# A change to a kernel

A Trainium2 kernel in raw Bass. Each change is traced through the code before it is run; then its result is given, and at the end why.

## The inputs

From the reference program:

~~~python
D_MODEL = 1024
BATCH = 1
SEQ = 512
DEPTH = 2
HEAD_DIM = 64
N_GROUP_HEADS = 4
GROUP_WIDTH = N_GROUP_HEADS * HEAD_DIM
MIX_WIDTH = 4 * GROUP_WIDTH
MLA_Q_RANK = 256
MLA_KV_RANK = 128
MLA_NOPE = 64
MLA_ROPE = 32
MLA_V = 64
SWA_KV_HEADS = 2
SWA_WINDOW = 128
IDX_HEADS = 8
IDX_DIM = 32
DSA_TOPK = 256
FOX_HEADS = 4
D_FF = 4 * D_MODEL
ROPE_THETA = 10000.0
Q_BLOCK = 128
EPS = 1e-6
IN_SPLITS = (
    MLA_Q_RANK, MLA_KV_RANK, MLA_ROPE,
    GROUP_WIDTH, SWA_KV_HEADS * HEAD_DIM, SWA_KV_HEADS * HEAD_DIM,
    GROUP_WIDTH, GROUP_WIDTH, GROUP_WIDTH, IDX_HEADS * IDX_DIM, IDX_DIM, IDX_HEADS,
    GROUP_WIDTH, GROUP_WIDTH, GROUP_WIDTH, FOX_HEADS,
)
IN_WIDTH = sum(IN_SPLITS)
DEPTH_2 = 1
HEADS_PER_GROUP = 8
ATTN_GROUPS = ((128, 1), (512, 4), (2048, 16))
N_GROUPS = len(ATTN_GROUPS)
N_ATTN_HEADS = N_GROUPS * HEADS_PER_GROUP
ATTN_WIDTH = HEADS_PER_GROUP * HEAD_DIM
QKV_WIDTH = N_GROUPS * 3 * ATTN_WIDTH
BLOCK = 128
POOL_WINDOWS = (2, 4, 8, 16)
def setup_inputs(seed=0):
    out = dict(first_inputs(seed))
    for name, value in second_inputs(seed + 1).items():
        if name != "x":
            out[name + "_2"] = value
    return out
def setup_inputs(seed=0):
    import zlib
    import numpy as np
    out = dict(_drawn_inputs(seed))
    spreads = {}
    factors = {'mla_q_norm': 8.0,
     'mla_kv_norm': 6.039,
     'swa_sinks': 8.0,
     'fox_b_f': 2.867,
     'norm_g_2': 3.683,
     'b_ada_2': 8.0,
     'pool_scale_2': 3.308}
    for name, (base, spread) in spreads.items():
        noise = np.random.default_rng([zlib.crc32(name.encode()), seed]).standard_normal(out[name].shape)
        drawn = base * np.exp(spread * noise) if base else spread * noise
        out[name] = __import__('jax').numpy.asarray(drawn.astype(out[name].dtype))
    for name, factor in factors.items():
        out[name] = (out[name] * factor).astype(out[name].dtype)
    return out
~~~

## The kernel

This version passes the check below. Parts that the changes do not touch are left out, as marked.

~~~python
from contextlib import ExitStack
import itertools
import math
import numpy as np
import concourse.bass as bass
from concourse import mybir
F32 = mybir.dt.float32
F32R = mybir.dt.float32r
BF16 = mybir.dt.bfloat16
ALU = mybir.AluOpType
ACT = mybir.ActivationFunctionType
AX = mybir.AxisListType
P = 128
D_MODEL = 1024
SEQ = 512
DEPTH = 2
TT = SEQ // P
KT = D_MODEL // P
D_FF = 4 * D_MODEL
# ... lines 20 to 39 left out
HALF_K = KT // 2
# ... lines 41 to 44 left out
PROJ_JOBS = 6
OUT_JOB = PROJ_JOBS
FFN_JOB = OUT_JOB + 2
FFN_GROUPS = 4
UP_JOBS = 2
# ... lines 50 to 61 stand in the diff
    order = [("U", 0, n) for n in range(4)]
    for g in range(FFN_GROUPS):
        more = g + 1 < FFN_GROUPS
# ... lines 65 to 71 stand in the diff
FFN_AT = {piece: n for n, piece in enumerate(FFN_ORDER)}
LAYER_HALVES = 2 * len(FFN_ORDER)
LAYER_PRODUCTS = FFN_GROUPS * NP
LAYER_UPS = 4 * FFN_GROUPS
assert len(FFN_ORDER) % 2 == 0
# ... lines 77 to 90 left out
def number_turns():
    qk, pt, taker = {}, {}, []
    def add(places, key, who):
        places[key] = len(taker)
        taker.append(who)
# ... lines 96 to 122 left out
SIDE = ([("L",)] + [("U", t) for t in range(TT)] + [("K",)]
# ... lines 124 to 127 left out
def units(n):
    return {"L": ("st", "s"), "U": ("s", "s"), "K": ("st", "s"), "P": ("to", "t"), "F": ("s", ""), "M": ("s", "s")}[SIDE[n][0]]
def number_units(odd):
    at = {}
# ... lines 132 to 174 left out
    before = np.where(j > i, 0.0, NEG)
# ... lines 176 to 194 left out
COL_GP = COL_GA + D_MODEL
# ... lines 196 to 201 left out
UNIT0 = DEPTH * LAYER_UNITS
PIECE0 = DEPTH * LAYER_PIECES
TR0 = DEPTH * LAYER_TR
SM2_POOL = 0
SC0 = DEPTH * LAYER_SC
OV0 = DEPTH * LAYER_OV
# ... lines 208 to 256 left out
ROLES = ("B11", "B12", "B22", "B21", "T2")
def next_roles(at):
    return {"B11": at["B12"], "B12": at["B22"], "B22": at["B21"], "B21": at["T2"], "T2": at["B11"]}
def raw_places():
    orders, roles = [list(range(RAW_SLOTS))], []
    for l in range(DEPTH):
        s = orders[-1]
        at = dict(zip(ROLES, (MORE_RAW, s[0], s[1], s[2], s[3])))
        for g in range(FFN_GROUPS):
            roles.append(at)
            at = next_roles(at)
        at = roles[-1]
        orders.append([at["T2"], at["B12"], at["B11"], at["B21"]])
# ... lines 270 to 273 left out
def role_slot(l, g, role):
    return RAW_ROLES[FFN_GROUPS * l + g][role]
def up_slot(l, g, n):
    return RAW_ORDER[l][n] if g == 0 else role_slot(l, g - 1, ("T2", "B12", "T2", "B11")[n])
def product_slot(l, g, p):
    role = PRODUCTS[p][1]
    return role_slot(l, g, {"T3": "B12", "T1": "B11", "T4": "B21"}.get(role, role))
def ffn_loads(l):
    order = [("U", 0, n) for n in range(4)] + [("B", 0, role) for role in ROLES[:4]]
    for g in range(1, FFN_GROUPS):
        order += [("U", g, n) for n in range(4)] + [("B", g, role) for role in ROLES[:4]]
    return order
def load_slot(l, what):
    kind, g, n = what
    return up_slot(l, g, n) if kind == "U" else role_slot(l, g, n)
def count_loads():
    counts, at = [0] * (RAW_SLOTS + 1), {}
    def add(key, slot, parts=1):
        counts[slot] += 16 * parts
        at[key] = counts[slot]
    for l in range(DEPTH):
# ... lines 295 to 298 left out
    for c in range(TOTAL_PIECES - PIECE0):
        add((DEPTH, c), raw_slot(DEPTH, c))
# ... lines 301 to 307 left out
        self.eng, self.sem, self.n = eng, sem, 0
# ... lines 309 to 318 left out
        self.nc, self.at = nc, at
    def place(self, name, shape, dt=F32):
        t = self.nc.alloc_sbuf_tensor_at(name, shape, dt, offset=self.at)
        self.at += -(-(2 if dt == BF16 else 4) * math.prod(shape[1:]) // 32) * 32
        return t
    def align(self):
        self.at = -(-self.at // LINE) * LINE
def build(nc, A, out):
    ctx = ExitStack()
    with ctx:
        def sem(name):
            return ctx.enter_context(nc.semaphore(name))
# ... lines 331 to 352 left out
        c_col = base.place("c_col", [P, KT])
# ... lines 354 to 357 left out
        X = base.place("X", [P, TT, D_MODEL])
# ... lines 359 to 362 left out
        room = Room(nc, hT_at)
        h_hi, h_lo = room.place("h_hi", [P, KT, SEQ], F32R), room.place("h_lo", [P, KT, SEQ], F32R)
        free_at = room.at
        room = Room(nc, hT_at)
# ... lines 367 to 370 left out
        room = Room(nc, free_at)
# ... lines 372 to 407 left out
        room = Room(nc, xn_at)
        junk = room.place("junk", [P, TT, D_MODEL])
        def block_tile(where, name, dt):
            return where.place(name, [P, HALF_K, SEQ // 2], dt)
        room = Room(nc, free_at)
# ... lines 413 to 416 left out
        low_of["A11_kept"], low_of["S1"], low_of["S4"], low_of["A22"] = (
            block_tile(again_low, n, F32R) for n in ("a11_kept", "s1_low", "s4_low", "a22_low"))
        sum_of = {"A11": hidden[:, 0], "A21": hidden[:, 1], "S1": hidden[:, 1], "A12": hidden[:, 2], "S4": hidden[:, 2],
                  "A22": hidden[:, 3]}
        low_of["A12"] = block_tile(room, "a12_low", F32R)
        xn2_at = room.at
        high_of = {"A12": block_tile(room, "a12_high", F32R)}
        low_of["A11"] = block_tile(room, "a11_low", F32R)
        high_of["S2"] = block_tile(room, "s2_high", F32R)
        low_at = room.at
        low_of["S2"] = block_tile(room, "s2_low", F32R)
        s2_end = room.at
        sum_of["S2"] = block_tile(Room(nc, low_at), "s2_sum", F32)
        low_of["S3"] = block_tile(room, "s3_low", F32R)
        sum_of["S3"] = block_tile(Room(nc, s2_end), "s3_sum", F32)
        high_of["S3"] = block_tile(room, "s3_high", F32R)
        high_of["A11"] = high_of["S4"] = block_tile(room, "a11_high", F32R)
        high_of["S1"], high_of["A22"] = block_tile(room, "s1_high", F32R), block_tile(room, "a22_high", F32R)
# ... lines 435 to 444 stand in the diff
        room = Room(nc, xn2_at)
        xn2 = room.place("xn2", [P, TT, D_MODEL])
        h_full = room.place("h_full", [P, 2, SEQ])
        last_at = room.at
        room = Room(nc, free_at)
# ... lines 450 to 460 left out
        def again(at, name, dt=F32, shape=(P, 4, SEQ)):
# ... lines 462 to 472 left out
        room = Room(nc, last_at)
        gate_row, gain_row = room.place("gate_row", [P, D_MODEL]), room.place("gain_row", [P, D_MODEL])
# ... lines 475 to 513 left out
        sum_made = {n: sem(f"{n.lower()}_made") for n in ("T1", "T2", "T3", "T4", "S1", "S2", "S3", "S4")}
        act_high = {a: sem(f"{a.lower()}_high_ready") for a, _ in PRODUCTS}
        act_low = {a: sem(f"{a.lower()}_low_ready") for a, _ in PRODUCTS}
        squared, bank_summed, sum_taken, half_spent = (
            sem(n) for n in ("squared", "bank_summed", "sum_taken", "half_spent"))
        dve_step = sem("dve_step")
        b2_loaded, gain2_loaded = sem("b2_loaded"), sem("gain2_loaded")
# ... lines 521 to 527 stand in the diff
        x_scaled, hot_loaded, pool_w_loaded = sem("x_scaled"), sem("hot_loaded"), sem("pool_w_loaded")
        mod_ready, full_ready, neg2_ready, prob2_ready = (
            sem(n) for n in ("mod_ready", "full_ready", "neg2_ready", "prob2_ready"))
        combine_max, combine_exp = sem("combine_max"), sem("combine_exp")
        even2_filled, odd2_filled, even2_taken, odd2_taken = (
# ... lines 533 to 537 left out
        def product_no(l, g, p):
            return l * LAYER_PRODUCTS + NP * g + p
        def blocks_upto(a, l, g):
            return (l * FFN_GROUPS + g) * (1 if a in WHOLE else 2)
        def piece_source(l, piece):
            kind, g, n = piece
            return raw_at(up_slot(l, g, n) if kind == "U" else product_slot(l, g, n))
        def wait_source(eng, l, piece, hh):
            kind, g, n = piece
            if kind == "U":
                eng.wait_ge(raw_loaded[up_slot(l, g, n)], LOADED[l, piece])
            elif PRODUCTS[n][1][0] == "T":
                eng.wait_ge(sum_made[PRODUCTS[n][1]], 2 * (l * FFN_GROUPS + g) + hh + 1)
            else:
                role = PRODUCTS[n][1]
# ... lines 553 to 555 left out
        def wait_up_split(eng, l, g, n, hh=1):
            eng.wait_ge(ups_low, 2 * (l * LAYER_UPS + 4 * g + n) + hh + 1)
        def wait_product_split(eng, l, g, p, hh=1):
# ... lines 559 to 561 left out
        def wait_taken(eng, l, g, p, r=1):
            eng.wait_ge(sum_taken, 2 * product_no(l, g, p) + r + 1)
        def wait_raw_free(sp, l, slot_c):
            g = FFN_GROUPS - 1
            if slot_c == 0:
                wait_product_split(sp, l, g, P_S2)
                sp.wait_ge(sum_made["T1"], 2 * (l * FFN_GROUPS + g) + 2)
                sp.wait_ge(sum_made["T4"], 2 * (l * FFN_GROUPS + g) + 2)
            else:
                wait_product_split(sp, l, g, (None, P_S3, P_S1, P_A22)[slot_c])
        def weights2(job, half):
            if job < U_JOB:
                g, s = B2_GROUPS[(job - QKV) // 3], (job - QKV) % 3
                w, c0, k0 = A["w_in_2"], COL_QKV + (3 * g + s) * D_ATTN, half * HALF_K
            elif job < BRANCH:
                c0 = {Z_JOB: COL_Z, U_JOB: COL_U, ZP_JOB: COL_ZP, GATE_JOBS: COL_GA, GATE_JOBS + 1: COL_GA + 512,
                      GATE_JOBS + 2: COL_GP, GATE_JOBS + 3: COL_GP + 512}[job]
                w, k0 = A["w_in_2"], half * HALF_K
            elif job < OUT2:
                w, c0, k0 = A["w_pool_br_2"] if half else A["w_attn_br_2"], 512 * (job - BRANCH), 0
            else:
                w, c0, k0 = A["w_out_2"], 512 * (job - OUT2), half * HALF_K
# ... lines 584 to 587 left out
        def second_params(sp):
            sp.wait_ge(tr_drained, TR0 + PAIR_CREDIT)
            column = lambda v: v.rearrange("(k p) -> p k", p=P)
            for dst, src in (
                (gain_row[:], A["final_norm"].unsqueeze(0).broadcast_to([P, D_MODEL])),
                (norm_col[:], column(A["norm_g_2"][0, :])),
                (mod_b[:], column(A["b_ada_2"][0, 0:2 * D_MODEL])),
                (gate_row[:], A["b_ada_2"][0:1, 2 * D_MODEL:3 * D_MODEL].broadcast_to([P, D_MODEL])),
                (pool_gain[:], column(A["pool_scale_2"][0, :])),
                (inv_count[:], c_count[:, :, :]),
            ):
                sp.dma_start(dst, src, allow_slow_non_contiguous=True).then_inc(b2_loaded, 16)
        def second_loads(sp):
            for job in range(OUT2 + 2):
                for half in range(2):
                    c = 2 * job + half
                    if c < RAW_SLOTS:
                        wait_raw_free(sp, DEPTH - 1, c)
                    else:
                        sp.wait_ge(low_ready, PIECE0 + c + 1)
                    s = raw_slot(DEPTH, c)
                    sp.dma_start(raw[:, s], weights2(job, half)).then_inc(raw_loaded[s], 16)
                if job == QKV + 1:
# ... lines 611 to 616 left out
                    sp.dma_start(pool_w, A["pool_w_2"][0].rearrange("g c e -> c g e")).then_inc(pool_w_loaded, 16)
                    sp.wait_ge(x_scaled, 1)
                    sp.dma_start(gain_row[:], A["final_g_2"].unsqueeze(0).broadcast_to([P, D_MODEL])
# ... lines 620 to 658 left out
        def second_scalar(act, last_piece):
            def ahead(job, half):
                c = 2 * (job + 1) + half
                s = raw_slot(DEPTH, c)
                if job + 1 < OUT2 + 1:
                    act.wait_ge(raw_loaded[s], LOADED[DEPTH, c])
# ... lines 665 to 670 left out
                else:
                    act.wait_ge(half_used, DEPTH * LAYER_JOBS + job + 1 - (2 if job >= OUT2 else 0))
                act.activation(w_hi[:, c % SPLIT_SLOTS], raw[:, s], ACT.Copy).then_inc(high_ready, 1)
            second_squares(act, 6, 8)
            act.wait_ge(var_ready, DEPTH + 1)
# ... lines 676 to 760 left out
            for j in range(2):
                at = slice(512 * j, 512 * j + 512)
                for t in range(TT):
                    act.wait_ge(x_added, TT * j + t + 1)
                    act.activation(xn2[:, t, at], X[:, t, at], ACT.Square, scale=D_MODEL ** -0.5,
                                   accum_out=halves[:, j, 0, t:t + 1]).then_inc(half_squared, 1)
                    if j:
                        if t:
                            left_half(t - 1)
                        act.wait_ge(var_ready, DEPTH + 1 + t + 1)
                        act.activation(std[:, t:t + 1], var[:, t:t + 1], ACT.Sqrt).then_inc(std_ready, 1)
            left_half(TT - 1)
        def second_vector(dve, step, root, normal_rows):
# ... lines 774 to 777 left out
            def scaled_row(t):
                dve.wait_ge(std_ready, DEPTH + 1 + t + 1)
# ... lines 780 to 785 left out
                dve.scalar_tensor_tensor(X[:, t, 512:D_MODEL], X[:, t, 512:D_MODEL], r, gain_row[:, 512:D_MODEL],
                                         ALU.mult, ALU.mult).then_inc(out_ready, 1)
            def gate_weights():
                for half in range(2):
                    c = 2 * (OUT2 + 1) + half
                    s = raw_slot(DEPTH, c)
                    dve.wait_ge(raw_loaded[s], LOADED[DEPTH, c])
                    gate = gate_row[:, 512:D_MODEL].unsqueeze(1).broadcast_to([P, HALF_K, 512])
# ... lines 794 to 800 left out
            dve.engine_nop().then_inc(var_ready, 1)
            dve.wait_ge(std_ready, DEPTH + 1)
# ... lines 803 to 938 left out
            dve.engine_nop().then_inc(split_ready, 1)
# ... lines 940 to 976 left out
        def second_tensor(pe, three, product, in_rows, in_columns, turn):
# ... lines 978 to 981 left out
            pe.wait_ge(ada_ready, 1)
            pe.wait_ge(bank_drained, UNIT0 + UNITS_CREDIT)
            for k in range(2 * KT):
                ins = pe.matmul(G[:, 1, k:k + 1], ada_sum[:, P * k:P * k + P], ones[:, 0:1], start=True, stop=True)
            ins.then_inc(mod_filled, 1)
            for n in range(2):
                at = slice(2 * D_MODEL + 512 * n, 2 * D_MODEL + 512 * n + 512)
                ins = pe.matmul(G[:, 2 + n, :], ones, ada_sum[:, at], start=True, stop=True)
# ... lines 990 to 1105 left out
        def head_rows(p, what, e, t):
# ... lines 1107 to 1109 left out
            if g == "A":
# ... lines 1111 to 1113 left out
        def head_width(p):
            return {"D": FOX_K, "A": MLA_QK, "C": P}[PAIRS[p][0]]
# ... lines 1116 to 1119 left out
        def score_scale(p):
            return (MLA_QK if PAIRS[p][0] == "A" else HD) ** -0.5
# ... lines 1122 to 1128 left out
        def mixed(g, n):
            return {"D": mixT_da, "A": mixT_da, "B": mixT_bc, "C": mixT_bc}[g][:, n + (2 if g in "AC" else 0), :]
# ... lines 1131 to 1139 left out
        def _(sp):
# ... lines 1141 to 1147 left out
            for l in range(DEPTH):
                number = l * LAYER_PIECES
                for c in range(FIRST_GROUP_PIECE):
# ... lines 1151 to 1155 left out
                    if job < PROJ_JOBS:
                        at = 0
                        for c0, c1 in PROJ_PARTS[job]:
                            sp.dma_start(raw[:, slot, :, at:at + c1 - c0], cols(A["w_in"], l, half, c0, c1)
                                         ).then_inc(raw_loaded[slot], 16)
                            at += c1 - c0
                    else:
                        n0 = 512 * (job - OUT_JOB)
                        sp.dma_start(raw[:, slot], cols(A["w_out"], l, half, n0, n0 + 512)
                                     ).then_inc(raw_loaded[slot], 16)
                    if c == 0 and l == 0:
                        for t in range(TT):
                            sp.dma_start(X[:, t, :], A["x"][0, P * t:P * t + P, :]).then_inc(x_loaded[t], 16)
# ... lines 1169 to 1172 left out
                    if c == 1 and l:
                        sp.wait_ge(tr_drained, l * LAYER_TR + PAIR_CREDIT)
                        sp.dma_start(gain1[:], A["norm1"][l].rearrange("(k p) -> p k", p=P), allow_slow_non_contiguous=True
                                     ).then_inc(gain1_loaded, 16)
                    if c == (1 if l else 3):
                        for dst, src in (
                            (gain2[:], A["norm2"][bass.ds(l, 1), :].rearrange("l (k p) -> p (l k)", p=P)),
                            (q_gain[:], A["mla_q_norm"][bass.ds(l, 1), :].rearrange("l (k p) -> p (l k)", p=P)),
                            (kv_gain[:], A["mla_kv_norm"][bass.ds(l, 1), :].rearrange("l (k p) -> p (l k)", p=P)),
                            (sinks[:], A["swa_sinks"][bass.ds(l, 1), :].broadcast_to([P, HEADS])),
                            (gate_bias[:], A["fox_b_f"][bass.ds(l, 1), :].broadcast_to([P, HEADS])),
                        ):
                            sp.dma_start(dst, src, allow_slow_non_contiguous=True).then_inc(params_loaded, 16)
                    if c == 3 and l == 0:
                        sp.dma_start(hot[0:NUM_BUCKETS + 1], c_hot[:, :, :]).then_inc(hot_loaded, 16)
                        sp.dma_start(rel_row[0:NUM_BUCKETS, :], A["rel_bias_2"]).then_inc(hot_loaded, 16)
                        sp.dma_start(c_col[:], A["c_2"][0, :].rearrange("(k p) -> p k", p=P),
                                     allow_slow_non_contiguous=True).then_inc(c_loaded, 16)
# ... lines 1191 to 1197 left out
                    if c == 7:
                        sp.dma_start(w_uq[:], A["mla_w_uq"][bass.ds(l, 1), :, :].rearrange("l (k p) n -> p (l k) n", p=P)
                                     ).then_inc(mla_w_loaded, 16)
                        sp.dma_start(w_ukv[:], A["mla_w_ukv"][bass.ds(l, 1), :, :].rearrange("l p n -> p (l n)")
                                     ).then_inc(mla_w_loaded, 16)
                def load_up(g, n):
                    j, half = n // 2, n % 2
                    kh = slice(half * HALF_K, (half + 1) * HALF_K)
                    n0 = D_MODEL * g + 512 * j
                    slot = up_slot(l, g, n)
                    sp.dma_start(raw_at(slot), A["w_up"][l].rearrange("(k p) n -> p k n", p=P)[:, kh, n0:n0 + 512]
                                 ).then_inc(raw_loaded[slot], 16)
                def load_down(g, role):
                    rows = D_MODEL * g + 512 * (role in ("B21", "B22"))
                    n0 = 512 * (role in ("B11", "B21"))
                    slot = role_slot(l, g, role)
                    sp.dma_start(raw_at(slot), A["w_down"][l, rows:rows + 512, n0:n0 + 512].rearrange("(k p) n -> p k n", p=P)
                                 ).then_inc(raw_loaded[slot], 16)
                def load_modulation(count):
# ... lines 1217 to 1248 stand in the diff
                    wait_up_split(sp, l, g, 0)
# ... lines 1250 to 1266 stand in the diff
            pool.sem_inc(low_ready, RAW_SLOTS)
            def split_low(l, number, c, n=512):
                pool.wait_ge(high_ready, number + 1)
                for k in range(0, HALF_K, 2):
                    part = slice(k, k + 2)
# ... lines 1272 to 1285 left out
            for l in range(DEPTH):
# ... lines 1287 to 1295 left out
                def up_low(g, n):
                    f = FFN_AT["U", g, n]
# ... lines 1298 to 1302 left out
                def weights_sum(g, name, minuend, place, t2_half):
                    for hh in range(2):
                        part = slice(2 * hh, 2 * hh + 2)
                        pool.wait_ge(sum_made["T2"], t2_half + hh + 1)
                        pool.tensor_tensor(raw_at(place)[:, part], raw_at(minuend)[:, part],
                                           raw_at(role_slot(l, g, "T2"))[:, part], ALU.subtract).then_inc(sum_made[name], 1)
                for g in range(FFN_GROUPS):
                    t2_half = 2 * (l * FFN_GROUPS + g)
# ... lines 1311 to 1313 left out
                    wait_product_split(pool, l, g, P_A11)
                    weights_sum(g, "T1", role_slot(l, g, "B22"), role_slot(l, g, "B11"), t2_half)
                    wait_product_split(pool, l, g, P_A12)
                    weights_sum(g, "T4", role_slot(l, g, "B21"), role_slot(l, g, "B21"), t2_half)
                    if g + 1 < FFN_GROUPS:
                        for n in range(4):
                            up_low(g + 1, n)
            with pool.Fori(0, (TOTAL_PIECES - PIECE0) // RAW_SLOTS) as i:
                for c in range(RAW_SLOTS):
                    split_low(DEPTH, i * RAW_SLOTS + (PIECE0 + c), c)
        @block.scalar
        def _(act):
            def split_high(l, c, jobs_before, n=512):
                s = raw_slot(l, c)
                act.wait_ge(raw_loaded[s], LOADED[l, c])
                if l and c < 2:
                    wait_summed(act, l - 1, FFN_GROUPS - 1, (P_S4, P_A22)[c])
# ... lines 1331 to 1335 left out
            def square_sum(t, first=0, end=D_MODEL, to=sumsq):
# ... lines 1337 to 1345 left out
            act.dma_start(gain1[:], A["norm1"][0].rearrange("(k p) -> p k", p=P), allow_slow_non_contiguous=True
# ... lines 1347 to 1353 left out
            for l in range(DEPTH):
# ... lines 1355 to 1357 left out
                def ahead(job, half):
                    if job == OUT_JOB + 1:
                        weight_high(half)
                        return
                    split_high(l, 2 * (job + 1) + half, jobs + (job + 1), A_W if job == JOB_IDX else 512)
                def weight_half(f, hh):
                    part = slice(2 * hh, 2 * hh + 2)
                    wait_source(act, l, FFN_ORDER[f], hh)
                    if f < 2:
                        if f:
                            act.wait_ge(bank_filled, unit + TT * FFN_JOB)
                        else:
                            act.wait_ge(half_used, jobs + FFN_JOB)
                    else:
                        kind, g, n = FFN_ORDER[f - 2]
                        if kind == "P" and hh == 0:
                            act.wait_ge(half_spent, product_no(l, g, n) + 1)
                        elif kind == "P":
                            wait_summed(act, l, g, n)
                        elif n % 2 == 0:
                            act.wait_ge(half_used, jobs + FFN_JOB + UP_JOBS * g + n // 2 + 1)
                        else:
                            act.wait_ge(bank_filled, unit + TT * (FFN_JOB + UP_JOBS * g + n // 2 + 1))
                    act.activation(w_hi[:, f % SPLIT_SLOTS, part], piece_source(l, FFN_ORDER[f])[:, part], ACT.Copy
                                   ).then_inc(ffn_high, 1)
                def weight_high(f):
                    for hh in range(2):
                        weight_half(f, hh)
# ... lines 1386 to 1436 left out
                def start(n):
# ... lines 1438 to 1448 left out
                    elif kind == "U":
# ... lines 1450 to 1494 left out
                else:
                    high_T(gain1, tr + TR_NORM1, 0, HALF_K)
                    last_piece()
                    wait_taken(act, l - 1, FFN_GROUPS - 1, P_A22)
                    for t in range(TT):
                        high_T(gain1, tr + TR_NORM1, HALF_K + t, HALF_K + t + 1)
                        ins = square_sum(t, 512, D_MODEL)
# ... lines 1502 to 1581 left out
                def up_tile(g, j, t):
                    no = TT * (FFN_JOB + UP_JOBS * g + j) + t + 1
                    act.wait_ge(bank_filled, unit + no)
                    tile = hidden[:, 2 * j:2 * j + 2, t, :]
                    act.activation(tile, G[:, t, :].rearrange("p (h n) -> p h n", h=2), ACT.Relu).then_inc(bank_drained, 1)
                    act.wait_ge(bank_drained, unit + no + UNITS_CREDIT)
                    act.activation(tile, tile, ACT.Square).then_inc(squared, 1)
                def block_high(g, a, hh=None):
                    part = slice(0, HALF_K) if hh is None else slice(2 * hh, 2 * hh + 2)
                    if a[0] == "S":
                        act.wait_ge(sum_made[a], blocks_upto(a, l, g) + (hh or 0) + 1)
                    else:
                        tiles = TT * (2 * (l * FFN_GROUPS + g) + (a != "A11"))
                        act.wait_ge(squared, tiles + (HALF_K if hh is None else 2 * hh + 2))
                    if a == "S4":
                        wait_summed(act, l, g, P_A11)
                    if a == "A11" and g:
                        wait_summed(act, l, g - 1, P_S4)
                    act.activation(high_of[a][:, part], sum_of[a][:, part], ACT.Copy).then_inc(act_high[a], 1)
                def products_high(g):
                    at = lambda p: FFN_AT["P", g, p]
                    more, last = g + 1 < FFN_GROUPS, l == DEPTH - 1
# ... lines 1604 to 1631 stand in the diff
                    weight_high(at(P_A22))
# ... lines 1633 to 1639 stand in the diff
                    if last:
                        act.activation(std[:], inv_square[:], ACT.Sqrt).then_inc(tables_warm, 1)
                        act.wait_ge(tables_warm, 2)
                        second_squares(act, 4, 6)
                    else:
                        wait_taken(act, l, g, P_S4)
# ... lines 1646 to 1649 left out
                def first_blocks_high(g):
                    for a in ("A11", "S3"):
                        for hh in range(2):
                            block_high(g, a, hh)
                def second_blocks_high(g):
                    weight_high(FFN_AT["P", g, P_A11])
                    for t in range(2):
                        up_tile(g, 1, t)
                    block_high(g, "A12", 0)
                    up_tile(g, 1, 2)
                    block_high(g, "S2", 0)
                weight_high(FFN_AT["U", 0, 2])
                for t in range(TT):
                    up_tile(0, 0, t)
                weight_high(FFN_AT["U", 0, 3])
                first_blocks_high(0)
                second_blocks_high(0)
                for g in range(FFN_GROUPS):
                    products_high(g)
                def last_piece(l=l):
                    split_high(l + 1, 1, 0, 512 if l == DEPTH - 1 else IDX_W)
            second_scalar(act, last_piece)
        @block.vector
        def _(dve):
# ... lines 1674 to 1684 left out
            def mean_squares(norm_no):
# ... lines 1686 to 1688 left out
                return dve.tensor_scalar(var[:], sumsq[:], 1.0 / D_MODEL, EPS, ALU.mult, ALU.add)
# ... lines 1690 to 1718 left out
            for l in range(DEPTH):
# ... lines 1720 to 1730 left out
                dve.engine_nop().then_inc(rstd_ready, 1)
# ... lines 1732 to 1745 left out
                def top_rounds(count=None):
# ... lines 1747 to 1751 left out
                    for r in itertools.islice(rounds, count):
                        top_round(1 + r // ROUNDS, r % ROUNDS)
                        if r % ROUNDS == ROUNDS - 1:
                            mark(1 + r // ROUNDS)
                            if r // ROUNDS:
                                dve.engine_nop().then_inc(heads_ready, 1)
# ... lines 1758 to 1769 left out
                def latent_scales():
# ... lines 1771 to 1774 left out
                    dve.engine_nop().then_inc(m_rstd_ready, 1)
# ... lines 1776 to 1789 left out
                def chores(n, output):
                    if n < NS and SIDE[n][0] == "U":
# ... lines 1792 to 1794 left out
                    if n == AT["K",] - 1:
                        stored(JOB_B)
                        rotate(rows_b[:, :, 0:384].rearrange("p t (h d) -> p t h d", h=6), rope64, 6, 32)
                        dve.engine_nop().then_inc(window_ready, 1)
# ... lines 1799 to 1817 left out
                def start(n):
# ... lines 1819 to 1834 left out
                    elif kind == "U":
# ... lines 1836 to 1885 left out
                for n in range(AT["M",]):
                    if n and "t" in units(n - 1)[0]:
                        take_more(n - 1)
                    if n == AT["U", 0]:
# ... lines 1890 to 1900 left out
                dve.engine_nop().then_inc(heads_ready, 1)
# ... lines 1902 to 1966 left out
                step.restart()
                last = l == DEPTH - 1
                ada_parts = iter(range(ADA_PARTS))
                def add_modulation(count):
                    if not last:
# ... lines 1972 to 1979 stand in the diff
                def wait_made(name, g, hh):
                    dve.wait_ge(sum_made[name], blocks_upto(name, l, g) + hh + 1)
                def block_sum(g, name, first, second, op, hh):
                    part = slice(0, HALF_K) if hh is None else slice(2 * hh, 2 * hh + 2)
                    return dve.tensor_tensor(sum_of[name][:, part], sum_of[first][:, part], sum_of[second][:, part], op)
                def sum_s3(g, hh):
                    squares_ready(g, 0, hh)
                    block_sum(g, "S3", "A11", "A21", ALU.subtract, hh).then_inc(sum_made["S3"], 1)
                def sums_s1_s2(g, hh):
                    squares_ready(g, 1, hh)
                    step.done(block_sum(g, "S1", "A21", "A22", ALU.add, hh))
                    ins = block_sum(g, "S2", "S1", "A11", ALU.subtract, hh)
                    ins.then_inc(sum_made["S2"], 1)
                    if hh:
                        dve.engine_nop().then_inc(sum_made["S1"], 1)
                def sum_s4(g):
                    wait_made("S2", g, 1)
                    dve.wait_ge(act_low["A12"], blocks_upto("A12", l, g) + 2)
                    block_sum(g, "S4", "A12", "S2", ALU.subtract, None).then_inc(sum_made["S4"], 1)
                    dve.wait_ge(sum_made["S4"], l * FFN_GROUPS + g + 1)
                def block_low(g, a, hh=None):
                    part = slice(0, HALF_K) if hh is None else slice(2 * hh, 2 * hh + 2)
                    dve.wait_ge(act_high[a], blocks_upto(a, l, g) + (hh or 0) + 1)
                    dve.tensor_tensor(low_of[a][:, part], sum_of[a][:, part], high_of[a][:, part].bitcast(F32), ALU.subtract
                                      ).then_inc(act_low[a], 1)
                def weight_low(g, p, hh):
                    f = FFN_AT["P", g, p]
                    part = slice(2 * hh, 2 * hh + 2)
                    dve.wait_ge(ffn_high, l * LAYER_HALVES + 2 * f + hh + 1)
                    dve.tensor_tensor(w_lo[:, f % SPLIT_SLOTS, part], raw_at(product_slot(l, g, p))[:, part],
                                      w_hi[:, f % SPLIT_SLOTS, part].bitcast(F32), ALU.subtract).then_inc(downs_low, 1)
                def sum_t3(g):
                    wait_loaded(dve, l, g, "B12")
                    wait_loaded(dve, l, g, "B22")
                    to, other = (raw_at(role_slot(l, g, role)) for role in ("B12", "B22"))
                    for hh in range(2):
                        part = slice(2 * hh, 2 * hh + 2)
                        dve.tensor_tensor(to[:, part], other[:, part], to[:, part], ALU.subtract).then_inc(sum_made["T3"], 1)
                def sum_t2(g):
                    wait_loaded(dve, l, g, "B11")
                    wait_up_split(dve, l, g, 3)
                    to, a, b = (raw_at(role_slot(l, g, role)) for role in ("T2", "B12", "B11"))
                    for hh in range(2):
                        part = slice(2 * hh, 2 * hh + 2)
                        dve.wait_ge(sum_made["T3"], 2 * (l * FFN_GROUPS + g) + hh + 1)
                        dve.tensor_tensor(to[:, part], a[:, part], b[:, part], ALU.add).then_inc(sum_made["T2"], 1)
                def take_sum(g, p, r):
                    tokens, half, before = GOES_TO[p]
                    wait_summed(dve, l, g, p, r)
                    if before is not None:
                        wait_taken(dve, l, g, before, r)
# ... lines 2031 to 2037 stand in the diff
                        wait_taken(dve, l, g, p, r)
                        dve.tensor_tensor(xn2[:, t, at], X[:, t, at], gain_row[:, at], ALU.mult).then_inc(scaled_ready, 1)
                def before_products(g):
                    weight_low(g, P_A11, 0)
                    weight_low(g, P_A11, 1)
                    sums_s1_s2(g, 0)
                    block_low(g, "A12", 0)
                def group(g):
                    more = g + 1 < FFN_GROUPS
# ... lines 2047 to 2105 stand in the diff
                        for hh in range(2):
                            block_low(g, a, hh)
# ... lines 2108 to 2122 stand in the diff
                step.restart()
            second_vector(dve, step, inverse_root, normal_rows)
        @block.tensor
        def _(pe):
            def three(dst, a_hi, a_lo, b_hi, b_lo, first, last, more=False):
                pe.matmul(dst, a_hi, b_hi, start=first, stop=False, skip_group_check=more)
                pe.matmul(dst, a_hi, b_lo, start=False, stop=False, skip_group_check=more)
                return pe.matmul(dst, a_lo, b_hi, start=False, stop=last, skip_group_check=more)
            def product(unit, number, operands, n=512, inputs_ready=None, between=None, hosted=None, tile_ready=None):
                for half in range(2):
# ... lines 2133 to 2136 left out
                    order = [(n % TT, n // TT) if by_k else (n // HALF_K, n % HALF_K) for n in range(TT * HALF_K)]
                    for pos, (t, kk) in enumerate(order):
# ... lines 2139 to 2188 left out
            for l in range(DEPTH):
# ... lines 2190 to 2240 left out
                def start(n):
# ... lines 2242 to 2260 left out
                    elif kind == "U":
# ... lines 2262 to 2320 left out
                else:
                    for k in range(HALF_K):
                        wait_taken(pe, l - 1, FFN_GROUPS - 1, P_S4 if k < 2 else P_A22, 1 if k < 2 else k - 2)
                        turn_rows(tr + TR_NORM1, x_columns, k, k + 1)
                product(unit + TT * JOB_IDX, number + 2 * JOB_IDX, in_rows(h_hi, h_lo, IDX_W), IDX_W,
                        tile_ready=lambda k: pe.wait_ge(tr_drained, tr + (TR_NORM1 + k + 1 + PAIR_CREDIT)),
                        hosted=half_turned(tr + TR_NORM1, lambda: wait_taken(pe, l - 1, FFN_GROUPS - 1, P_A22) if l else None))
# ... lines 2328 to 2426 left out
                def up_half(g, n):
# ... lines 2428 to 2431 left out
                    order = [(n % TT, n // TT) if first else (n // HALF_K, n % HALF_K) for n in range(TT * HALF_K)]
# ... lines 2433 to 2481 left out
def kernel(**inputs):
# ... lines 2483 to 2492 left out
    for i, (shape, dtype) in enumerate(_OUTS):
        dt = _mybir.dt.from_np(_np.dtype(dtype))
        outs.append(nc.dram_tensor(f"out_{i}_dram", shape, dt, kind="ExternalOutput").ap())
# ... lines 2496 to 2499 left out
~~~

## The check

Each version is built for the chip and then run in the instruction-level simulator with its race detector on. The run must end, and the outputs must be finite and agree with the reference within bounds. A version can fail by a data race, a semaphore race, a deadlock, NaN or inf, wrong values, a read of memory that it has not written, or a refusal by the build. The simulator fills memory that was never written with NaN and refuses most reads of bytes that still belong to an earlier tile.

## Change 1, to the kernel above

~~~diff
--- before.py
+++ after.py
@@ -50,12 +50,12 @@
 LAYER_JOBS = FFN_JOB + FFN_GROUPS * UP_JOBS
 LAYER_UNITS = TT * LAYER_JOBS
 LAYER_PIECES = 2 * FFN_JOB
-PRODUCTS = (("A11", "B11"), ("A12", "B21"), ("S2", "T2"), ("S3", "T3"), ("S1", "T1"), ("S4", "B22"), ("A22", "T4"))
+PRODUCTS = (("A11", "B11"), ("A12", "B21"), ("S2", "T2"), ("S1", "T1"), ("S3", "T3"), ("S4", "B22"), ("A22", "T4"))
 NP = len(PRODUCTS)
-P_A11, P_A12, P_S2, P_S3, P_S1, P_S4, P_A22 = range(NP)
-LONG_BANK = (True, False, True, True, False, False, True)
-READ_BEFORE = (P_A22, P_S4, P_A11, P_S2, P_A12, P_S1, P_S3)
-GOES_TO = ((0, 1, None), (0, 1, P_A11), (0, 0, None), (1, 0, None), (1, 0, P_S3), (0, 0, P_S2), (1, 1, None))
+P_A11, P_A12, P_S2, P_S1, P_S3, P_S4, P_A22 = range(NP)
+LONG_BANK = (True, False, True, False, True, False, True)
+READ_BEFORE = (P_A22, P_S4, P_A11, P_A12, P_S2, P_S1, P_S3)
+GOES_TO = ((0, 1, None), (0, 1, P_A11), (0, 0, None), (1, 0, None), (1, 0, P_S1), (0, 0, P_S2), (1, 1, None))
 CONTINUES = (P_S2, P_S3, P_A22, P_S4)
 WHOLE = ("S1", "S4", "A22")
 def ffn_pieces():
@@ -65,7 +65,7 @@
         for p in range(NP):
             order.append(("P", g, p))
             if more:
-                order += {P_S3: [("U", g + 1, 0)], P_S1: [("U", g + 1, 1)],
+                order += {P_S3: [("U", g + 1, 0)], P_S4: [("U", g + 1, 1)],
                           P_A22: [("U", g + 1, 2), ("U", g + 1, 3)]}.get(p, [])
     return order
 FFN_ORDER = ffn_pieces()
@@ -435,10 +435,11 @@
         raw_more = room.place("raw_more", [P, HALF_K, 512])
         ffn_end = room.at
         junk_left = Room(nc, ffn_end).place("junk_left", [P, TT, 512])
-        w_ada = room.place("w_ada", [P, D_MODEL])
+        w_ada = [room.place("w_ada0", [P, D_MODEL])]
         room.align()
         ada_sum = room.place("ada_sum", [P, 3 * D_MODEL])
         ada_end = room.at
+        w_ada.append(room.place("w_ada1", [P, D_MODEL]))
         relu = Room(nc, hidden_at).place("relu", [P, 2, SEQ])
         def raw_at(slot):
             return raw_more[:] if slot == MORE_RAW else raw[:, slot]
@@ -521,7 +522,8 @@
         rel_ready, line_filled, line_ready, line_saved = (
             sem(n) for n in ("rel_ready", "line_filled", "line_ready", "line_saved"))
         skew_saved, bias_loaded = sem("skew_saved"), sem("bias_loaded")
-        c_loaded, ada_loaded, ada_free, ada_ready = (sem(n) for n in ("c_loaded", "ada_loaded", "ada_free", "ada_ready"))
+        c_loaded, ada_free, ada_ready = (sem(n) for n in ("c_loaded", "ada_free", "ada_ready"))
+        ada_loaded = [sem(f"ada_loaded{i}") for i in range(2)]
         mod_filled, mod_taken, scaled_ready = sem("mod_filled"), sem("mod_taken"), sem("scaled_ready")
         half_squared, xn2_ready = sem("half_squared"), sem("xn2_ready")
         x_added, gated, tail_rooted, left_ready = sem("x_added"), sem("gated"), sem("tail_rooted"), sem("left_ready")
@@ -1217,32 +1219,32 @@
                     if l < DEPTH - 1:
                         return
                     for n in itertools.islice(ada_parts, count):
-                        sp.wait_ge(ada_free, n + 1)
                         k, at = n // 3, D_MODEL * (n % 3)
-                        sp.dma_start(w_ada[:], A["w_ada_2"][0, P * k:P * k + P, at:at + D_MODEL]).then_inc(ada_loaded, 16)
+                        if n >= 2:
+                            sp.wait_ge(ada_free, n - 1)
+                        sp.dma_start(w_ada[n % 2][:], A["w_ada_2"][0, P * k:P * k + P, at:at + D_MODEL]).then_inc(ada_loaded[n % 2], 16)
                 ada_parts = iter(range(ADA_PARTS))
                 for n in range(4):
                     slot_free(number + FIRST_GROUP_PIECE + n + 1)
                     load_up(0, n)
                 sp.wait_ge(mix_split, (l + 1) * KT)
                 load_down(0, "B11")
-                load_modulation(1)
+                load_modulation(2)
                 wait_up_split(sp, l, 0, 0)
                 load_down(0, "B12")
                 wait_up_split(sp, l, 0, 1)
                 load_down(0, "B22")
-                if l == DEPTH - 1:
-                    second_params(sp)
                 load_modulation(2)
                 wait_up_split(sp, l, 0, 2)
                 load_down(0, "B21")
-                load_modulation(4)
+                load_modulation(3)
                 for g in range(1, FFN_GROUPS):
                     sums = 2 * (l * FFN_GROUPS + g)
                     wait_product_split(sp, l, g - 1, P_S2)
                     sp.wait_ge(sum_made["T1"], sums)
                     sp.wait_ge(sum_made["T4"], sums)
                     load_up(g, 0)
+                    load_modulation(1)
                     wait_product_split(sp, l, g - 1, P_S3)
                     load_up(g, 1)
                     load_modulation(1)
@@ -1250,17 +1252,21 @@
                     load_up(g, 2)
                     wait_product_split(sp, l, g - 1, P_S1)
                     load_up(g, 3)
-                    load_modulation(3)
-                    wait_up_split(sp, l, g, 1)
-                    load_down(g, "B11")
                     wait_product_split(sp, l, g - 1, P_S4)
                     load_down(g, "B12")
                     load_modulation(1)
+                    wait_up_split(sp, l, g, 1)
+                    load_down(g, "B11")
+                    load_modulation(1)
                     wait_product_split(sp, l, g - 1, P_A22)
                     load_down(g, "B22")
+                    load_modulation(1)
                     wait_up_split(sp, l, g, 2)
                     load_down(g, "B21")
                     load_modulation(1)
+                if l == DEPTH - 1:
+                    sp.wait_ge(ada_ready, 1)
+                    second_params(sp)
             second_loads(sp)
         @block.gpsimd
         def _(pool):
@@ -1604,28 +1610,29 @@
                     up_tile(g, 1, 3)
                     weight_half(at(P_A12), 0)
                     block_high(g, "A12", 1)
+                    block_high(g, "S2", 1)
                     weight_half(at(P_A12), 1)
-                    block_high(g, "S2", 1)
                     weight_high(at(P_S2))
+                    block_high(g, "S1")
+                    weight_high(at(P_S1))
                     block_high(g, "A22")
-                    block_high(g, "S1")
-                    weight_high(at(P_S3))
+                    weight_half(at(P_S3), 0)
                     block_high(g, "S4")
+                    weight_half(at(P_S3), 1)
                     if more:
                         up = lambda n: FFN_AT["U", g + 1, n]
                         weight_high(up(0))
-                        weight_high(at(P_S1))
+                        weight_high(at(P_S4))
                         weight_high(up(1))
-                        weight_high(at(P_S4))
-                        for t in range(TT):
+                        weight_high(at(P_A22))
+                        for t in range(3):
                             up_tile(g + 1, 0, t)
-                        weight_high(at(P_A22))
                         weight_high(up(2))
+                        up_tile(g + 1, 0, 3)
                         first_blocks_high(g + 1)
                         weight_high(up(3))
                         second_blocks_high(g + 1)
                         return
-                    weight_high(at(P_S1))
                     if last:
                         second_squares(act, 0, 2)
                     weight_high(at(P_S4))
@@ -1633,7 +1640,7 @@
                     if last:
                         second_squares(act, 2, 4)
                     else:
-                        wait_taken(act, l, g, P_S1)
+                        wait_taken(act, l, g, P_S3)
                         for t in (2, 3):
                             left_square(t)
                     split_high(l + 1, 0, 0, 512 if last else IDX_W)
@@ -1972,8 +1979,8 @@
                         return
                     for n in itertools.islice(ada_parts, count):
                         k, at = n // 3, slice(D_MODEL * (n % 3), D_MODEL * (n % 3) + D_MODEL)
-                        dve.wait_ge(ada_loaded, 16 * (n + 1))
-                        dve.scalar_tensor_tensor(ada_sum[:, at], w_ada[:], c_col[:, k:k + 1], ada_sum[:, at], ALU.mult,
+                        dve.wait_ge(ada_loaded[n % 2], 16 * (n // 2 + 1))
+                        dve.scalar_tensor_tensor(ada_sum[:, at], w_ada[n % 2][:], c_col[:, k:k + 1], ada_sum[:, at], ALU.mult,
                                                  ALU.add).then_inc(ada_free if n < ADA_PARTS - 1 else ada_ready, 1)
                 def squares_ready(g, j, hh):
                     dve.wait_ge(squared, TT * (2 * (l * FFN_GROUPS + g) + j) + 2 * hh + 2)
@@ -2031,7 +2038,7 @@
                     t, at = 2 * tokens + r, slice(512 * half, 512 * half + 512)
                     dve.scalar_tensor_tensor(X[:, t, at], S[:, 2 * LONG_BANK[p] + r, :], inv_square[:, t:t + 1], X[:, t, at],
                                              ALU.mult, ALU.add).then_inc(sum_taken, 1)
-                    if last and g == FFN_GROUPS - 1 and p in (P_A12, P_S1, P_S4, P_A22):
+                    if last and g == FFN_GROUPS - 1 and p in (P_A12, P_S3, P_S4, P_A22):
                         if p == P_A12 and r == 0:
                             dve.wait_ge(b2_loaded, 6 * 16)
                             wait_summed(dve, l, g, p)
@@ -2047,59 +2054,51 @@
                     sums_s1_s2(g, 1)
                     weight_low(g, P_A12, 0)
                     block_low(g, "A12", 1)
+                    sum_s4(g)
+                    block_low(g, "S2", 0)
+                    block_low(g, "S2", 1)
                     weight_low(g, P_A12, 1)
+                    weight_low(g, P_S2, 0)
                     take_sum(g, P_A11, 0)
-                    sum_s4(g)
+                    weight_low(g, P_S2, 1)
                     take_sum(g, P_A11, 1)
-                    block_low(g, "S2", 0)
-                    weight_low(g, P_S2, 0)
-                    block_low(g, "S2", 1)
-                    weight_low(g, P_S2, 1)
+                    block_low(g, "S1")
+                    weight_low(g, P_S1, 0)
                     take_sum(g, P_A12, 0)
+                    weight_low(g, P_S1, 1)
+                    take_sum(g, P_A12, 1)
+                    take_sum(g, P_S2, 0)
+                    take_sum(g, P_S2, 1)
                     weight_low(g, P_S3, 0)
-                    take_sum(g, P_A12, 1)
                     weight_low(g, P_S3, 1)
+                    block_low(g, "S4")
                     block_low(g, "A22")
                     if more:
                         add_modulation(1)
-                    block_low(g, "S1")
-                    block_low(g, "S4")
-                    take_sum(g, P_S2, 0)
-                    if not more:
-                        weight_low(g, P_S1, 0)
-                    take_sum(g, P_S2, 1)
-                    if not more:
-                        weight_low(g, P_S1, 1)
+                    take_sum(g, P_S1, 0)
+                    take_sum(g, P_S1, 1)
+                    weight_low(g, P_S4, 0)
                     take_sum(g, P_S3, 0)
-                    weight_low(g, P_S4 if not more else P_S1, 0)
                     take_sum(g, P_S3, 1)
-                    weight_low(g, P_S4 if not more else P_S1, 1)
+                    weight_low(g, P_S4, 1)
                     if more:
-                        add_modulation(3)
-                        weight_low(g, P_S4, 0)
-                    take_sum(g, P_S1, 0)
-                    if not more:
-                        weight_low(g, P_A22, 0)
-                    take_sum(g, P_S1, 1)
-                    if not more:
-                        weight_low(g, P_A22, 1)
-                    if more:
-                        weight_low(g, P_S4, 1)
-                        add_modulation(1)
-                        for hh in range(2):
-                            sum_s3(g + 1, hh)
-                        for hh in range(2):
-                            weight_low(g, P_A22, hh)
+                        add_modulation(2)
+                    weight_low(g, P_A22, 0)
+                    weight_low(g, P_A22, 1)
                     take_sum(g, P_S4, 0)
                     take_sum(g, P_S4, 1)
                     if more:
+                        add_modulation(1)
+                        sum_s3(g + 1, 0)
+                        sum_t3(g + 1)
+                        sum_s3(g + 1, 1)
+                        add_modulation(1)
                         first_blocks_low(g + 1)
                     take_sum(g, P_A22, 0)
                     take_sum(g, P_A22, 1)
                     if more:
+                        sum_t2(g + 1)
                         add_modulation(1)
-                        sum_t3(g + 1)
-                        sum_t2(g + 1)
                         before_products(g + 1)
                 def first_blocks_low(g):
                     for a in ("A11", "S3"):
@@ -2108,15 +2107,14 @@
                 if last:
                     dve.wait_ge(c_loaded, 16)
                     step.done(dve.memset(ada_sum[:], 0.0))
-                    dve.engine_nop().then_inc(ada_free, 1)
-                add_modulation(1)
+                add_modulation(2)
                 sum_t3(0)
                 add_modulation(2)
                 sum_s3(0, 0)
                 sum_s3(0, 1)
                 first_blocks_low(0)
                 sum_t2(0)
-                add_modulation(3)
+                add_modulation(2)
                 before_products(0)
                 for g in range(FFN_GROUPS):
                     group(g)
~~~

### Trace

1. Hunks in diff order.
 - PRODUCTS, the P_ indices, LONG_BANK, READ_BEFORE, GOES_TO: S1 now precedes S3.
 - ffn_pieces: U1 follows S4.
 - w_ada becomes two tiles, the second at ada_end.
 - ada_loaded becomes two semaphores.
 - SP: new ada_free gate, new load_modulation counts, B12 before B11, second_params moved last behind ada_ready.
 - Scalar: split order, and P_S3 in place of P_S1 for left_square.
 - Vector: ada waits, scaled set, order inside group, engine_nop on ada_free removed.

2. Algebra. The long bank holds A11, +S2, +S3, +A22; the short bank holds A12, then S1, then S1+S4. New LONG_BANK (T,F,T,F,T,F,T) for A11,A12,S2,S1,S3,S4,A22 gives the same banks as before. CONTINUES goes by name, and S3 still continues S2 while S4 continues S1. READ_BEFORE by index: A11←A22, A12←S4, S2←A11, S1←A12, S3←S2, S4←S1, A22←S3. Each is the previous user of that bank.

3. GOES_TO: (1,0) receives S1, then S3 with before=P_S1; (0,0) receives S2, then S4 with before P_S2. Vector takes run A11,A12,S2,S1,S3,S4,A22, which is index order, so sum_taken = 2*product_no+r+1 is met by the right take. downs_low order on Vector is A12,S2,S1,S3,S4,A22 after A11, also index order.

4. Split slots, f%2. For g<3 the order is A11,A12,S2,S1,S3,U0,S4,U1,A22,U2,U3. Scalar issues exactly this. f-2 gates: S1←A12, S3←S2, U0←S1 (half_spent, then summed), S4←S3, U1←U0 (half_used), A22←S4, U2←U1 (bank_filled), U3←A22. In g=3: S4←S1 and A22←S3. All come from weight_half by formula.

5. Can Scalar and Vector lock? Scalar's block_high S2,1 needs sums_s1_s2(g,1), which needs up_tile 3, issued earlier by Scalar. Vector's block_low A12,1 needs block_high A12,1, which sits before it. sum_s4 waits for S2 made and act_low A12, both just issued. weight_low S1,0 needs half_spent A12, with no Vector take of A12 in the way: A12 needs only S4 of the previous group taken. weight_low S3 comes after take S2, whose product needs only A11 taken. No cycle appears.

6. In-place tiles. s2_sum and s2_low share low_at. sum_s4 reads S2 and is waited on before block_low S2 overwrites it; block_low waits for act_high on the same half. S3's sum and low share s2_end: sum_s3(g+1,0) writes where PE reads S3(g). squares_ready(g+1,0,0) needs squared, from bank_filled of U0/U1, which follow S3 in FFN_ORDER. PE matmuls complete in program order by the Trainium skill's TensorE page. Ordered, if PE follows FFN_ORDER; its loop is left out.

7. high_of S4 is high_of A11: block_high still has wait_summed A11, and for g>0 A11 waits on S4. hidden[:,1] (S1) is overwritten by up_tile(g+1,0), after U1 and so after S1's product.

8. Raw slots at g=1. U1 takes old B12 (T3) after S3's split; U3 takes old B11 (T1) after S1's; B12 takes old B22 after S4's; B11 takes U1's slot after up split 1; B22 takes T4's after A22's; B21 takes U2's after up split 2. Swapping B12 and B11 touches different slots, so LOADED per slot holds. sum_t3(1), now earlier, waits for B12 and B22.

9. Does SP reach B22 while Vector sits in sum_t3(1)? Parts: SP 2+2+3=7, then six per group. n=7 needs ada_free 6 (Vector did 2+2+2). n=8 needs 7: first add in group 0, n=6. n=9 needs 8 and n=10 needs 9: add(2) does 7 and 8. B22 then issues. n=11 needs 10: n=9 is added before sum_t3. n=12 needs 11: n=10, added after sum_t3, which has its loads. Middle, group 1: n=12 leads and the pattern repeats by six. Last: SP n=23 follows B22 of g=3; Vector's 6+18=24 adds end at n=23, giving ada_ready in group 2. SP needs ada_free 22 there, from n=21, which Vector adds before sum_t3(3). The SP total of 25 is cut by islice if ADA_PARTS is 24, as k=n//3 over eight k implies.

10. Semaphore counts: part n waits ada_loaded[n%2] ≥ 16*(n//2+1). n+2 is issued only after part n is added, so each semaphore has one DMA in flight, as the DMA page asks. The removed nop shifts ada_free by one; n-1 matches.

11. second_params late: Vector at take A12 of g=3 waits b2_loaded 96. SP gets there after g=3 loads and ada_ready, set before before_products(3). No g=3 take is needed by those loads. No cycle. w_ada1 beyond ada_end may share bytes with these parameter tiles (last_at appears to be redefined in left-out lines, since s3_high would otherwise lie under gate_row); ada_ready comes after the last read of w_ada1, and closes that either way.

12. Does anything old lie under w_ada when parts 0 and 1 land? Formerly even part 0 waited for Vector's nop after the memset. Now the guard is `sp.wait_ge(mix_split, (l + 1) * KT)` plus slot_free. raw_more, just below, is written by B11 under the same wait. Whether norm2 rows or attention tiles reach ffn_end..ada_end+4 KiB after mix_split is in left-out lines. junk_left aliases w_ada0, but its printed use is the layer boundary, long before. This stays open.

13. Tail: xn2 writes at S3's take land 8–14 KiB into xn2, over s2_high and s2_low, dead since S2 summed. S3 is now the last addend of (1,0), so scaling and left_square on P_S3 are right. second_squares(0,2) needs the A12 takes and their scaled rows, which need splits already issued and the b2_loaded wait of step 11. w_ada1 is an SBUF fp32 tile, legal for scalar_tensor_tensor; the space total cannot be formed.

14. Weighing: the reorder is consistent across all tables and printed engines. The riskiest access is the ungated DMA of parts 0 and 1 into w_ada, held only by the mix_split wait; next is PE's unseen order of ups. The forecast is a pass, with a data race as the main alternative.

Verdict before the run: it passes the check (chance of passing: 68 in 100).

### Result

The version passed the check.

## Why change 1 passed

A near version failed with a semaphore race:

~~~text
SemaphoreRace: DVE (I-5758) waits for semaphore $198 ada_loaded >= 16, which can be met by SP (I-417) (incremented it to 16) and also by SP (I-418) (incremented it to 32): on hardware the wait may pass after either.
~~~

From that version to this one:

~~~diff
--- before.py
+++ after.py
@@ -523,5 +523,6 @@
             sem(n) for n in ("rel_ready", "line_filled", "line_ready", "line_saved"))
         skew_saved, bias_loaded = sem("skew_saved"), sem("bias_loaded")
-        c_loaded, ada_loaded, ada_free, ada_ready = (sem(n) for n in ("c_loaded", "ada_loaded", "ada_free", "ada_ready"))
+        c_loaded, ada_free, ada_ready = (sem(n) for n in ("c_loaded", "ada_free", "ada_ready"))
+        ada_loaded = [sem(f"ada_loaded{i}") for i in range(2)]
         mod_filled, mod_taken, scaled_ready = sem("mod_filled"), sem("mod_taken"), sem("scaled_ready")
         half_squared, xn2_ready = sem("half_squared"), sem("xn2_ready")
@@ -1222,5 +1223,5 @@
                         if n >= 2:
                             sp.wait_ge(ada_free, n - 1)
-                        sp.dma_start(w_ada[n % 2][:], A["w_ada_2"][0, P * k:P * k + P, at:at + D_MODEL]).then_inc(ada_loaded, 16)
+                        sp.dma_start(w_ada[n % 2][:], A["w_ada_2"][0, P * k:P * k + P, at:at + D_MODEL]).then_inc(ada_loaded[n % 2], 16)
                 ada_parts = iter(range(ADA_PARTS))
                 for n in range(4):
@@ -1979,5 +1980,5 @@
                     for n in itertools.islice(ada_parts, count):
                         k, at = n // 3, slice(D_MODEL * (n % 3), D_MODEL * (n % 3) + D_MODEL)
-                        dve.wait_ge(ada_loaded, 16 * (n + 1))
+                        dve.wait_ge(ada_loaded[n % 2], 16 * (n // 2 + 1))
                         dve.scalar_tensor_tensor(ada_sum[:, at], w_ada[n % 2][:], c_col[:, k:k + 1], ada_sum[:, at], ALU.mult,
                                                  ALU.add).then_inc(ada_free if n < ADA_PARTS - 1 else ada_ready, 1)
~~~

The easiest place to break is the new double buffer. `load_modulation(2)` issues parts 0 and 1 with no wait between them, since `ada_free` is asked for only when `n >= 2`. Two loads are then in flight together.

With one shared `ada_loaded`, either load can bring the count to 16. The near version's message shows this: DVE I-5758 waits for `ada_loaded >= 16`, which SP I-417 or SP I-418 can meet. Vector could then read `w_ada[0]` before it has landed.

This version differs only in making `ada_loaded` a list of two semaphores, in `ada_loaded[n % 2]` on the load and in `dve.wait_ge(ada_loaded[n % 2], 16 * (n // 2 + 1))`. Part n+2 uses the same semaphore but waits `ada_free >= n + 1`, which part n's add supplies, so each semaphore has one load in flight. The same wait keeps part n+2 from overwriting a tile still being read.

The rule comes from the message and from the Trainium skill's DMA page, which asks for one semaphore per in-flight slot. The passing kernel before the change was protected by `sp.wait_ge(ada_free, n + 1)`, one load at a time.

The product reorder holds because `PRODUCTS`, `LONG_BANK`, `READ_BEFORE`, `GOES_TO` and the Scalar and Vector orders all moved together. A chip run is not run.

The trace in hindsight. The forecast was right. Step 10 decided it: one semaphore per tile, each with one DMA in flight. Its gate recounts correctly, as do step 9's 7 + 18 = 25 SP parts and 6 + 18 = 24 adds.

Step 12 is false in "its printed use is the layer boundary": `junk_left` is printed only where it is placed, and no use of it is shown. Step 12 left the memory under parts 0 and 1 open; the pass settles that for the simulator only. The same holds for the Tensor engine's order in step 6.

Step 11 guessed that `last_at` is redefined and that `w_ada1` may share bytes with parameter tiles. Step 13's reading of `second_squares` and step 9's value of `ADA_PARTS` rest on left-out lines.

To carry over. When a single DMA landing tile becomes two with loads issued ahead, check that each tile has its own completion semaphore, or that every increment a wait does not count is ordered after that wait or after the increments it counts, and that the reload of a tile waits for its last read.
